# A change to a kernel

A Trainium2 kernel in raw Bass. Each change is traced through the code before it is run; then its result is given, and at the end why.

## The inputs

From the reference program:

~~~python
D_MODEL = 1024
BATCH = 1
SEQ = 1024
DEPTH = 2
DEC_BATCH = 8
DEC_SEQ = 8
PAST_LEN = 8192
PAGE_SIZE = 128
GLA_HEADS = 4
GLA_DK = 32
GLA_DV = 64
GLA_WIDTH = GLA_HEADS * GLA_DV
GLA_LOWRANK = 16
GLA_GATE_TAU = 16.0
GLA_CHUNK = 32
LRU_WIDTH = 256
LRU_BLOCKS = 4
LRU_BLOCK_W = LRU_WIDTH // LRU_BLOCKS
CONV_WIDTH = 4
LRU_C = 8.0
MLA_HEADS = 8
MLA_NOPE = 64
MLA_ROPE = 32
MLA_V = 64
MLA_WIDTH = MLA_HEADS * MLA_V
MLA_Q_LORA = 256
MLA_KV_LORA = 128
ROPE_THETA = 10000.0
ATTN_Q_BLOCK = 128
MIX_WIDTH = GLA_WIDTH + LRU_WIDTH + MLA_WIDTH
D_FF = -(-8 * D_MODEL // (3 * 256)) * 256
DEEPNORM_ALPHA = (2.0 * DEPTH) ** 0.25
DEEPNORM_BETA = (8.0 * DEPTH) ** -0.25
IN_SIZES = (GLA_HEADS * GLA_DK, GLA_HEADS * GLA_DK, GLA_WIDTH, GLA_WIDTH, GLA_LOWRANK,
            LRU_WIDTH, LRU_WIDTH, MLA_Q_LORA, MLA_KV_LORA, MLA_ROPE)
IN_COLS = sum(IN_SIZES)
kernel_name = 'hybrid_gla_rglru_mla_deepnorm_adaln_step'
~~~

The reference program's inputs, by name, type and shape:

~~~text
x_prompt: float32 [1, 1024, 1024]
x_sample: float32 [8, 8, 1024]
c_prompt: float32 [1, 1024]
c_sample: float32 [8, 1024]
state_gla: float32 [2, 8, 4, 32, 64]
state_lru: float32 [2, 8, 256]
state_conv: float32 [2, 8, 3, 256]
cache_ckv: float32 [2, 640, 128, 128]
cache_krope: float32 [2, 640, 128, 32]
page_table: int32 [8, 64]
ln_in_g: float32 [1024]
ln_in_b: float32 [1024]
w_ada: float32 [2, 1024, 6144]
b_ada: float32 [2, 6144]
w_in: float32 [2, 1024, 1712]
gla_w_gate: float32 [2, 16, 128]
gla_b_gate: float32 [2, 128]
gla_norm_g: float32 [2, 64]
lru_conv_w: float32 [2, 4, 256]
lru_conv_b: float32 [2, 256]
lru_w_a: float32 [2, 4, 64, 64]
lru_b_a: float32 [2, 256]
lru_w_x: float32 [2, 4, 64, 64]
lru_b_x: float32 [2, 256]
lru_lambda: float32 [2, 256]
mla_q_norm_g: float32 [2, 256]
mla_w_uq: float32 [2, 256, 8, 96]
mla_kv_norm_g: float32 [2, 128]
mla_w_uk: float32 [2, 128, 8, 64]
mla_w_uv: float32 [2, 128, 8, 64]
w_out: float32 [2, 1024, 1024]
ln1_g: float32 [2, 1024]
ln1_b: float32 [2, 1024]
ffn_w_gu: float32 [2, 1024, 5632]
ffn_w_down: float32 [2, 2816, 1024]
ln2_g: float32 [2, 1024]
ln2_b: float32 [2, 1024]
~~~

## The kernel

This version passes the check below. Parts that the changes do not touch are left out, as marked.

~~~python
from contextlib import ExitStack
import numpy as np
import concourse.bass as bass
from concourse import mybir
F32 = mybir.dt.float32
BF16 = mybir.dt.bfloat16
F32R = mybir.dt.float32r
I32 = mybir.dt.int32
ALU = mybir.AluOpType
ACT = mybir.ActivationFunctionType
AX = mybir.AxisListType
P = 128
# ... lines 13 to 17 left out
SB, ST = 8, 8
TS = SB * ST
T = TP + TS
NBLK = 9
SMP = NBLK - 1
GROUPS = [(0, 384), (384, 384), (768, 320)]
PAST, PAGE = 8192, 128
H_GLA, DK, DV = 4, 32, 64
LOWRANK = 16
TAU = 16.0
GC = 32
# ... lines 29 to 42 left out
CA = 512
CB = LOWRANK + QL + L + ROPE
# ... lines 45 to 48 left out
C_ID, C_GP, C_LP, C_MP, C_GS, C_LS, C_MS, C_BD = 0, 128, 388, 516, 644, 780, 844, 908
C_CM, C_ONE, C_SM, C_RT, C_RC, C_CS, C_RM, C_SEL, C_II, C_N = 1164, 1292, 1420, 1932, 2220, 3308, 3820, 3828, 3837, 3901
def up(n):
    return -(-n // 32) * 32
def rows(blk):
    return P if blk < SMP else TS
# ... lines 55 to 92 left out
def build(nc, a, out, n_phys):
    ctx = ExitStack()
    with ctx:
        base0 = -(-nc.sbuf_base // 64) * 64
        def at(name, off, shape, dt=F32):
            return nc.alloc_sbuf_tensor_at(name, shape, dt, offset=base0 + off)[:]
        o_xt, o_ht, o_c = 0, KD * T * 4, 2 * KD * T * 4
        XT = at("xT", o_xt, [P, KD, T])
        HT = at("hT", o_ht, [P, KD, T])
        CST = at("consts", o_c, [P, C_N])
# ... lines 103 to 108 left out
        PRM = at("params", o, [P, Q_N]); o += up(Q_N * 4)
        EPS = at("eps", o, [P, 2]); o += up(32)
# ... lines 111 to 116 left out
        RS = at("ln_rstd", o, [P, 2, 1]); o += up(32)
# ... lines 118 to 123 left out
        GQT = at("gqT", o, [P, T]); o += up(T * 4)
        GKT = at("gkT", o, [P, T]); o += up(T * 4)
# ... lines 126 to 128 left out
        TOKA = at("gv_gg", o, [P, NBLK, CA]); o += up(NBLK * CA * 4)
        o_tokb = o
        TOKB = at("glr_dq_dkv_kr", o, [P, NBLK, CB]); o += up(NBLK * CB * 4)
        r2 = -(-o // 64) * 64
        end = nc.sbuf_usable_end - base0
# ... lines 134 to 136 left out
        def bank(i, n=1):
            return PSUM[:, i:i + n, :].rearrange("p b x -> p (b x)")
        ident = CST[:, C_ID:C_ID + P]
# ... lines 140 to 142 left out
        def sem(name):
            s = held[-1].enter_context(nc.semaphore(name))
            taken.append(s.num)
            return s
# ... lines 147 to 163 left out
        def chain(eng, name):
            s, n = sem(name), [0]
            def link(ins):
                n[0] += 1
                ins.then_inc(s, 1)
                eng.wait_ge(s, n[0])
            return link
        def bc(ap, n):
            return ap.unsqueeze(len(ap.shape)).to_broadcast(list(ap.shape) + [n])
# ... lines 173 to 312 left out
        def of(name, at=None):
            v = a[name] if name in a else out[name]
            names = "abcdefg"[:len(v.shape) - 1]
            return v[bass.ds(layer[0] if at is None else at, 1)].rearrange(f"o {' '.join(names)} -> (o {names[0]}) {' '.join(names[1:])}")
# ... lines 317 to 325 left out
        def stage_ada():
            s_w = [sem(f"w_ada_{i}_in") for i in range(NA1)]
            s_p, s_z, s_acc, s_row = sem("ada_params_in"), sem("ada_banks_zero"), sem("ada_rows_in_psum"), sem("ada_rows_kept")
# ... lines 329 to 366 left out
        ADA_PAIRS, ADA_BLK = 24, 3
# ... lines 368 to 380 left out
        def ada_pair(pe, pairs, q, s_aw, s_ac, s_aa):
            if q:
                pe.wait_ge(s_ac, q)
                ada_turn(pe, pairs[q - 1])
            pe.wait_ge(s_aw[q % 2], 16 * (q // 2 + 1))
            for k in range(KD):
                ins = ada_quarter(pe, bank(6)[:, 0:256].rearrange("p (m n) -> p m n", m=2), WAN[:, q % 2, :, k, :], k)
            ins.then_inc(s_aa, 1)
# ... lines 389 to 409 left out
        def stage_in():
# ... lines 411 to 420 left out
            with nc.Block() as block:
# ... lines 422 to 439 left out
                def _(pe):
                    def part(g, k):
                        kind, i, n = items[g]
                        first, last = k == 0, k == KD - 1
# ... lines 444 to 557 left out
        def stage_lru():
            s_in, s_st, s_out = sem("lru_weights_in"), sem("conv_state_placed"), sem("lru_stored")
            s_xc, s_g, s_r, s_sp, s_l, s_e = (sem(x) for x in (
                "xc_ready", "lru_gate_in_psum", "lru_sigmoid_done", "softplus_done", "decay_log", "decay_exp"))
            s_f, s_sq, s_ix, s_h, s_ge, s_hn = (sem(x) for x in (
                "lru_factor", "lru_root", "lru_ix", "lru_h", "lru_gelu", "lru_last"))
            with nc.Block() as block:
# ... lines 565 to 589 left out
                def _(pe):
                    pe.wait_ge(s_in, 48)
# ... lines 592 to 602 left out
                def _(act):
# ... lines 604 to 607 left out
                    act.activation(SPL[:, 1, :], SPL[:, 0, :], ACT.Ln, bias=1.0).then_inc(s_sp, 1)
                    for c in range(2):
                        for dst, b in ((LR, Q_BA), (LI, Q_BX)):
                            for t0, n in GROUPS:
                                act.wait_ge(s_g, g + 1)
                                act.activation(dst[:, c, t0:t0 + n], bank(g % 6)[:, 0:n], ACT.Sigmoid,
                                               bias=PRM[:, b + c:b + c + 1]).then_inc(s_r, 1)
                                g += 1
                    for c in range(2):
                        act.wait_ge(s_l, c + 1)
                        act.activation(LA[:, c], LR[:, c], ACT.Exp, scale=-1.0).then_inc(s_e, 1)
                        act.wait_ge(s_e, 2 * c + 1)
                        act.activation(LR[:, c], LR[:, c], ACT.Tanh).then_inc(s_e, 1)
                    for c in range(2):
                        act.wait_ge(s_f, c + 1)
                        act.activation(LF[:, c], LF[:, c], ACT.Sqrt).then_inc(s_sq, 1)
# ... lines 624 to 626 left out
                def _(dve):
                    lk = chain(dve, "lru_dve")
                    dve.wait_ge(s_sp, 1)
                    lk(dve.tensor_scalar(SP8, PRM[:, Q_LAM:Q_LAM + 2], -1.0, 0.0, ALU.mult, ALU.max))
                    lk(dve.tensor_tensor(SP8, SP8, SPL[:, 1, :], ALU.add))
                    lk(dve.tensor_scalar(SP8, SP8, LRU_C, None, ALU.mult))
                    dve.wait_ge(s_st, 1)
                    for c in range(2):
                        y, ys = XC[:, c, 0:TP], XC[:, c, TP:T].rearrange("p (b t) -> p b t", b=SB)
                        for kk in range(4):
                            w = PRM[:, Q_CW + 4 * c + kk:Q_CW + 4 * c + kk + 1]
                            x, xs = LXP[:, c, kk:kk + TP], LXS[:, c, :, kk:kk + ST]
                            if kk == 0:
                                b = PRM[:, Q_CB + c:Q_CB + c + 1]
                                dve.tensor_scalar(y, x, w, b, ALU.mult, ALU.add)
                                lk(dve.tensor_scalar(ys, xs, w, b, ALU.mult, ALU.add))
                            elif kk < 3:
                                dve.scalar_tensor_tensor(y, x, w, y, ALU.mult, ALU.add)
                                lk(dve.scalar_tensor_tensor(ys, xs, w, ys, ALU.mult, ALU.add))
                            else:
                                dve.scalar_tensor_tensor(y, x, w, y, ALU.mult, ALU.add)
                                dve.scalar_tensor_tensor(ys, xs, w, ys, ALU.mult, ALU.add).then_inc(s_xc, 1)
# ... lines 649 to 651 left out
                    for c in range(2):
                        dve.wait_ge(s_e, 2 * c + 2)
                        lk(dve.tensor_scalar(LF[:, c], LR[:, c], 1.0, None, ALU.add))
                        lk(dve.reciprocal(LF[:, c], LF[:, c]))
                        dve.scalar_tensor_tensor(LF[:, c], LR[:, c], 2.0, LF[:, c], ALU.mult,
                                                 ALU.mult).then_inc(s_f, 1)
                    for c in range(2):
# ... lines 659 to 661 left out
                        dve.wait_ge(s_sq, c + 1)
# ... lines 663 to 665 left out
                        lk(dve.tensor_tensor(us, us, H0[:, c, :], ALU.add))
                        lk(dve.memset(as_, 0.0))
                        dve.tensor_tensor_scan(XC[:, c], an, u, 0.0, ALU.mult, ALU.add).then_inc(s_h, 1)
                        dve.wait_ge(s_h, c + 1)
                        dve.tensor_copy(HN[:, c, 0:1], XC[:, c, TP - 1:TP])
                        ins = dve.tensor_copy(HN[:, c, 1:9], XC[:, c, TP:T].rearrange(
                            "p (b t) -> p b t", b=SB)[:, :, ST - 1])
                    ins.then_inc(s_hn, 1)
                    for c in range(2):
                        dve.wait_ge(s_ge, c + 1)
# ... lines 676 to 949 stand in the diff
        CKS = at("ckv_sample", o, [TS, P]); o += up(512)
        WUV = at("w_uv", o, [P, H * VD]); o += up(H * VD * 4)
        SNEW = at("scores_new", o, [H * ST, SB, TS]); o += up(SB * TS * 4)
        o_keep = o
        HP = H // 2
        V = at("v", o, [P, SMP, H * VD]); o += up(SMP * H * VD * 4)
        PTT = at("probsT", o, [P, 4, TP]); o += up(4 * TP * 4)
        WUK0 = at("w_uk_0", o, [P, 4 * NOPE]); o += up(4 * NOPE * 4)
        assert o <= o_tokb, (o, o_tokb)
        o = r2
# ... lines 960 to 967 left out
        assert o <= end, (o, end)
        PRL = at("probs_long", o_tokb, [P, 2, TP])
        PRS = at("probs_short", o_tokb + 2 * TP * 4, [P, 2, TP // 2])
        assert 3 * TP * 4 <= r2 - o_tokb
        WUKT = at("w_ukT", o_ht + 7 * T * 4, [NOPE, H, P])
        assert H * P <= T
# ... lines 974 to 978 left out
        NM = at("mla_neg_max", o, [P, 2]); o += up(32)
        SUMS = at("mla_sums", o, [P, 4]); o += up(32)
        RTMP = at("rope_tmp", o, [P, 384]); o += up(384 * 4)
        assert o <= r1
        def stage_mla_prompt():
            s_ing, s_inw, s_inv, s_inq = sem("mla_norms_in"), sem("w_uk_in"), sem("w_uv_in"), sem("w_uq_in")
            s_out, s_z, s_gs = sem("mla_rows_stored"), sem("mla_zeroed"), sem("q_norm_scaled")
            s_sq, s_rt, s_kr, s_kv, s_dq = (sem(x) for x in (
                "mla_sums_ready", "mla_root", "kr_rows_ready", "ckv_rows_ready", "q_rows_ready"))
            s_t, s_ta, s_td, s_kx = (sem(x) for x in (
# ... lines 989 to 993 left out
            s_pt, s_pc, s_o, s_or = (sem(x) for x in ("probs_turned", "probsT_ready", "o_in_psum", "o_read"))
            s_sn, s_nc = sem("scores_new_psum"), sem("scores_new_kept")
            turns = [("w", 0, 0), ("w", 1, 0), ("k", 0, 0), ("k", 1, 0), ("k", 2, 0), ("c", 0, 0), ("c", 1, 0), ("c", 2, 0)]
            turns += [("q", g, c) for g in range(3) for c in range(2)]
            t_act = [g for g, (kind, _, c) in enumerate(turns) if kind != "q" or c == 0]
            t_dve = [g for g in range(len(turns)) if g not in t_act]
            def turn_read(g):
                return (s_ta, t_act.index(g) + 1) if g in t_act else (s_td, t_dve.index(g) + 1)
# ... lines 1002 to 1027 left out
            with nc.Block() as block:
                @block.sync
                def _(sp):
                    sp.dma_start(GK, of("mla_kv_norm_g").partition_broadcast(P)).then_inc(s_ing, 16)
                    sp.dma_start(GQ, of("mla_q_norm_g").partition_broadcast(P)).then_inc(s_ing, 16)
                    sp.dma_start(WUK0, of("mla_w_uk")[:, 0:4 * NOPE]).then_inc(s_inw, 16)
                    sp.dma_start(WUK1, of("mla_w_uk")[:, 4 * NOPE:8 * NOPE]).then_inc(s_inw, 16)
                    sp.dma_start(WUV, of("mla_w_uv")).then_inc(s_inv, 16)
                    sp.dma_start(WUQ, of("mla_w_uq")).then_inc(s_inq, 16)
                    kv, kr = TOKB[:, :, B_KV:B_KV + L], KRN
                    sp.wait_ge(s_kr, 1)
                    sp.dma_start(of("kr_prompt").rearrange("(b p) l -> p b l", p=P), kr[:, 0:SMP]).then_inc(s_out, 16)
# ... lines 1040 to 1072 left out
                def _(pe):
# ... lines 1074 to 1129 left out
                    def scores(i):
# ... lines 1131 to 1142 left out
                        for b in range(-(-nk // 512)):
                            w = min(512, nk - 512 * b)
                            last = 512 * b + w == nk
                            o_ = bank(2 * (i % 2) + b)
# ... lines 1147 to 1150 left out
                    def turn(i):
                        pe.wait_ge(s_pn, i + 1)
                        for t in t_of[i]:
                            _, j0, n = tb[t]
                            if t >= 2:
                                pe.wait_ge(s_pc, t - 1)
                            for j in range(n):
                                ins = pe.transpose(bank(4 + t % 2)[:, j * P:j * P + P],
                                                   probs(i)[:, (j0 + j) * P:(j0 + j) * P + P], ident)
                            ins.then_inc(s_pt, 1)
# ... lines 1161 to 1190 left out
                def turned(eng, copy, g):
                    kind, i, c = turns[g]
                    eng.wait_ge(s_t, g + 1)
                    ps = bank(g % 8)
                    t0 = 4 * i * P
                    w = min(512, T - t0)
                    if kind == "w":
                        ins = copy(WUKT[:, 4 * i:4 * i + 4, :].rearrange("p h k -> p (h k)"), ps[0:NOPE, :])
                    elif kind == "k" and i == 2:
                        ins = copy(KRT, ps[0:ROPE, 0:w])
                    elif kind == "k":
                        ins = copy(KT[64:96, 0, t0:t0 + w], ps[0:ROPE, 0:w])
                    elif kind == "c":
                        ins = copy(CKT[:, t0:t0 + w], ps[:, 0:w])
                    else:
                        ins = copy(QNT[:, c, t0:t0 + w], ps[:, 0:w])
                    return ins
# ... lines 1208 to 1210 left out
                def _(act):
# ... lines 1212 to 1240 left out
                    def keep(m):
                        hp, qb, _ = items[2 * m]
                        act.wait_ge(s_o, m + 1)
                        act.copy(HT[:, 4 + hp, qb * P:qb * P + P],
                                 bank(6)[:, (m % 4) * P:(m % 4) * P + P]).then_inc(s_or, 1)
                    def scale(i):
# ... lines 1247 to 1252 left out
                    for i in range(NI):
# ... lines 1254 to 1259 left out
                        act.activation(probs(i)[:, 0:nk], bank(2 * (i % 2), 2)[:, 0:nk], ACT.Exp,
                                       bias=NM[:, i % 2:i % 2 + 1], accum_out=SUMS[:, i % 4:i % 4 + 1]).then_inc(s_ex, 1)
# ... lines 1262 to 1376 left out
        NMR = at("dec_neg_max", o, [P, SB, NCH + 1]); o += up(SB * (NCH + 1) * 4)
        MXD = at("dec_max", o, [P, 2, 1]); o += up(8)
        ALR = at("dec_rescale", o, [P, NS]); o += up(NS * 4)
        LSP = at("dec_sum_part", o, [P, NS]); o += up(NS * 4)
# ... lines 1381 to 1387 left out
        def stage_mla_sample():
            s_pg = [sem(f"pages_{i}_in") for i in range(NSL)]
            s_pk = [sem(f"pages_kr_{i}_in") for i in range(2)]
            s_k, s_ka, s_kd, s_s = (sem(x) for x in ("keys_turned", "keysT_kept_act", "keysT_kept_dve", "dec_scores"))
            s_mx, s_al, s_ex, s_t, s_pa, s_pd = (sem(x) for x in (
# ... lines 1393 to 1396 left out
            s_f, s_fp, s_fw, s_fo, s_fk, s_w, s_wc = (sem(x) for x in (
# ... lines 1398 to 1462 left out
                    def turn(s):
                        pe.wait_ge(s_ex, s + 1)
                        if s:
                            pe.wait_ge(s_pd, s)
                            pe.wait_ge(s_pa, s)
                        for y in range(2):
                            for i in range(4):
                                ins = pe.transpose(bank(5 + y)[:, i * P:i * P + P], PD[:, s % 2, y, i * P:i * P + P], ident)
                            ins.then_inc(s_t, 1)
# ... lines 1472 to 1957 left out
~~~

## The check

Each version is built for the chip and then run in the instruction-level simulator with its race detector on. The run must end, and the outputs must be finite and agree with the reference within bounds. A version can fail by a data race, a semaphore race, a deadlock, NaN or inf, wrong values, a read of memory that it has not written, or a refusal by the build. The simulator fills memory that was never written with NaN and refuses most reads of bytes that still belong to an earlier tile.

## Change 1, to the kernel above

~~~diff
--- before.py
+++ after.py
@@ -676,274 +676,354 @@
                         dve.tensor_tensor(HT[:, 2 + c, :], LG[:, c], XC[:, c], ALU.mult)
         o = r2
         GB = at("log_forget", o, [P, NBLK, P]); o += up(NBLK * P * 4)
-        GX = at("gla_tmp", o, [P, NBLK, H_GLA * DV]); o += up(NBLK * 256 * 4)
+        GX = at("gla_tmp", o, [P, 5, H_GLA * DV]); o += up(5 * 256 * 4)
         OG = at("gla_o", o, [P, NBLK, H_GLA * DV]); o += up(NBLK * 256 * 4)
-        EX = at("gla_exps", o, [P, 5, P]); o += up(5 * P * 4)
+        EX = at("gla_exps", o, [P, 2, 5, P]); o += up(10 * P * 4)
         EG = at("gla_chunk_decay", o, [P, 2, 8]); o += up(64)
-        QB = at("gla_q_blocks", o, [P, H_GLA, P]); o += up(512 * 4)
-        KP = at("gla_k_prime", o, [P, P]); o += up(512)
-        Q2 = at("gla_q_inter", o, [P, P]); o += up(512)
-        K2 = at("gla_k_inter", o, [P, P]); o += up(512)
-        AM = at("gla_attn", o, [P, H_GLA, P]); o += up(2048)
-        SR = at("gla_state_ring", o, [P, 5, 256]); o += up(5 * 1024)
-        SS0 = at("gla_sample_states", o, [P, SB, 256]); o += up(SB * 1024)
-        UM = at("gla_update", o, [P, 2, 256]); o += up(2048)
+        QB = at("gla_q_blocks", o, [P, 2, H_GLA, P]); o += up(1024 * 4)
+        KP = at("gla_k_prime", o, [P, 2, P]); o += up(1024)
+        Q2 = at("gla_q_inter", o, [P, 2, P]); o += up(1024)
+        K2 = at("gla_k_inter", o, [P, 2, P]); o += up(1024)
+        AM = at("gla_attn", o, [P, 2, H_GLA, P]); o += up(4096)
+        SR = at("gla_state_ring", o, [P, 12, DV]); o += up(12 * DV * 4)
+        SBD = at("gla_state_blocks", o, [P, 8, 256]); o += up(8 * 1024)
+        SSC = at("gla_sample_states", o, [P, SB, DV]); o += up(SB * DV * 4)
+        GLT = at("glrT", o, [LOWRANK + 1, T])
+        WG = at("gla_w_gate", o + up(T * 4), [LOWRANK + 1, P])
         Q2M = at("gla_q_by_seq", o, [P, SB, TS]); o += up(SB * TS * 4)
         K2M = at("gla_k_by_seq", o, [TS, SB, P]); o += up(SB * P * 4)
-        GLT = at("glrT", o, [LOWRANK, 2, P]); o += up(1024)
-        WG = at("gla_w_gate", o, [LOWRANK, P]); o += up(512)
-        BG = at("gla_b_gate", o, [1, P]); o += up(512)
         GN = at("gla_norm_g", o, [P, DV]); o += up(256)
         GS = at("gla_rms", o, [P, NBLK * H_GLA]); o += up(NBLK * 16)
-        assert o <= end, (o, end)
+        assert o <= (end - 1024) // 32 * 32, (o, end)
         def stage_gla():
-            s_in, s_si, s_out, s_z = sem("gla_in"), sem("gla_states_in"), sem("gla_stored"), sem("gla_zeroed")
-            s_gt, s_gc, s_gp, s_a, s_ab = (sem(x) for x in (
-                "glrT_in_psum", "glrT_copied", "gate_in_psum", "gate_abs_ln", "log_forget_ready"))
-            s_cum, s_cl, s_e, s_f, s_at_, s_am, s_o, s_u, s_s = (sem(x) for x in (
+            s_in, s_si, s_out, s_z, s_g1 = sem("gla_in"), sem("gla_states_in"), sem("gla_stored"), sem("gla_zeroed"), sem("glrT_ones")
+            s_gt, s_gca, s_gcd, s_gp, s_a, s_ab = (sem(x) for x in (
+                "glrT_in_psum", "glrT_copied_act", "glrT_copied_dve", "gate_in_psum", "gate_abs_ln", "log_forget_ready"))
+            s_cum, s_cl, s_e, s_f, s_at_, s_am, s_o, s_u, s_uh, s_s, s_bd = (sem(x) for x in (
                 "cumulated", "clamped", "gla_exp", "gla_factors", "attn_in_psum", "attn_masked",
-                "gla_o_in_psum", "update_in_psum", "state_ready"))
-            s_oc, s_k2, s_n, s_sg, s_og, s_t, s_tc = (sem(x) for x in (
-                "gla_o_copied", "sample_factors", "gla_rms_sum", "gla_silu", "gla_gated", "gla_turned", "gla_turn_read"))
+                "gla_o_in_psum", "update_in_psum", "update_half_in_psum", "states_ready", "state_blocks_ready"))
+            s_oc, s_k2, s_n, s_sq, s_sw, s_og, s_t, s_tc, s_td = (sem(x) for x in (
+                "gla_o_copied", "sample_factors", "gla_rms_sum", "gla_rms_root", "gate_silu", "gla_gated", "gla_turned",
+                "gla_turn_read_act", "gla_turn_read_dve"))
             s_aw = [sem("w_ada_pair_0_in"), sem("w_ada_pair_1_in")]
             s_aa, s_ac, s_at, s_av = sem("ada_rows_in_psum"), sem("ada_rows_kept"), sem("ada_turned"), sem("ada_ready")
-            s_uh = sem("update_half_in_psum")
             s_az = sem("ada_bank_zero")
             pairs = range(ADA_PAIRS)
-            UB = (4, 5, 2)
+            HALVES = [(0, 5), (5, NBLK)]
+            turns = [(c, b0, b1) for b0, b1 in ((0, 4), (4, 5), (5, NBLK)) for c in range(2)]
+            GCHUNKS = [(0, 4), (4, 8), (8, NBLK)]
+            def chunks(blk):
+                return P // GC if blk < SMP else SB
+            def gate_rows(g):
+                b0, b1 = GCHUNKS[g]
+                return (P, (b1 - b0) * P) if g < 2 else (TS, P)
             with nc.Block() as block:
                 @block.sync
                 def _(sp):
-                    sp.dma_start(WG, of("gla_w_gate")).then_inc(s_in, 16)
-                    sp.dma_start(BG, of("gla_b_gate")).then_inc(s_in, 16)
-                    sp.dma_start(GN, of("gla_norm_g").partition_broadcast(P)).then_inc(s_in, 16)
-                    sp.wait_ge(s_z, 2)
-                    for h in range(H_GLA):
-                        sp.dma_start(SS0[DK * h:DK * h + DK, :, DV * h:DV * h + DV],
-                                     of("gla_state")[DK * h:DK * h + DK]).then_inc(s_si, 16)
+                    sp.dma_start(WG[0:LOWRANK], of("gla_w_gate")).then_inc(s_in, 16)
+                    sp.dma_start(WG[LOWRANK:LOWRANK + 1], of("gla_b_gate")).then_inc(s_in, 16)
+                    sp.dma_start(GN, of("gla_norm_g").partition_broadcast(P)).then_inc(s_si, 16)
+                    sp.dma_start(SSC, of("gla_state")).then_inc(s_si, 16)
                     ada_load(sp, pairs, s_aw, s_aa)
-                    sp.wait_ge(s_s, SMP + SB)
-                    for h in range(H_GLA):
-                        b = slice(DK * h, DK * h + DK)
-                        sp.dma_start(of("gla_prompt")[b, :], SR[b, 0, DV * h:DV * h + DV]).then_inc(s_out, 16)
-                        sp.dma_start(of("gla_sample")[b], SS0[b, :, DV * h:DV * h + DV]).then_inc(s_out, 16)
-                    sp.wait_ge(s_out, 2 * H_GLA * 16)
+                    sp.wait_ge(s_s, SMP)
+                    sp.dma_start(of("gla_prompt"), SR[:, 4 * SMP % 12]).then_inc(s_out, 16)
+                    sp.wait_ge(s_s, NBLK)
+                    sp.dma_start(of("gla_sample"), SSC).then_inc(s_out, 16)
+                    sp.wait_ge(s_out, 32)
                 @block.gpsimd
                 def _(pool):
-                    lk = chain(pool, "gla_pool")
+                    pool.memset(GLT, 1.0).then_inc(s_g1, 1)
+                    pool.memset(TOKA[TS:P, SMP, :], 0.0).then_inc(s_z, 1)
+                    pool.memset(OG[TS:P, SMP, :], 0.0).then_inc(s_z, 1)
+                    pool.wait_ge(s_g1, 1)
+                    pool.wait_ge(s_z, 2)
+                    pool.memset(SR[:, 0, :], 0.0)
                     pool.memset(QB, 0.0).then_inc(s_z, 1)
-                    pool.wait_ge(s_z, 1)
-                    pool.memset(SS0, 0.0).then_inc(s_z, 1)
-                    pool.wait_ge(s_z, 2)
-                    lk(pool.memset(SR[:, 0, :], 0.0))
-                    lk(pool.memset(GB[TS:P, SMP, :], 0.0))
-                    lk(pool.memset(TOKA[TS:P, SMP, :], 0.0))
-                    pool.memset(OG[TS:P, SMP, :], 0.0).then_inc(s_z, 1)
-                def chunks(blk):
-                    return P // GC if blk < SMP else SB
+                    pool.memset(SBD, 0.0).then_inc(s_z, 1)
                 @block.tensor
                 def _(pe):
-                    pe.wait_ge(s_in, 48)
-                    for blk in range(NBLK):
-                        n = rows(blk)
-                        if blk >= 2:
-                            pe.wait_ge(s_gc, blk - 1)
-                        pe.transpose(bank(blk % 2)[0:LOWRANK, 0:n], TOKB[0:n, blk, 0:LOWRANK],
-                                     CST[0:n, C_ID:C_ID + n]).then_inc(s_gt, 1)
-                        pe.wait_ge(s_gc, blk + 1)
-                        o_ = bank(2 + blk // 4)[0:n, (blk % 4) * P:(blk % 4) * P + P]
-                        pe.matmul(o_, GLT[:, blk % 2, 0:n], WG, start=True, stop=False)
-                        pe.matmul(o_, CST[0:1, C_ONE:C_ONE + n], BG, start=False, stop=True).then_inc(s_gp, 1)
-                    pe.wait_ge(s_ab, 1)
-                    pe.wait_ge(s_az, 1)
-                    for blk in range(NBLK):
+                    for g, (b0, b1) in enumerate(GCHUNKS):
+                        for b in range(b0, b1):
+                            n = rows(b)
+                            ins = pe.transpose(bank(g)[0:LOWRANK, (b - b0) * P:(b - b0) * P + n], TOKB[0:n, b, 0:LOWRANK],
+                                               CST[0:n, C_ID:C_ID + n])
+                        ins.then_inc(s_gt, 1)
+                    pe.wait_ge(s_in, 32)
+                    for g, (b0, b1) in enumerate(GCHUNKS):
+                        if g == 1:
+                            pe.wait_ge(s_gcd, 1)
+                        else:
+                            pe.wait_ge(s_gca, g // 2 + 1)
+                        for b in range(b0, b1):
+                            n = rows(b)
+                            ins = pe.matmul(bank(3 + g)[0:n, (b - b0) * P:(b - b0) * P + P], GLT[:, b * P:b * P + n], WG,
+                                            start=True, stop=True)
+                        ins.then_inc(s_gp, 1)
+                    def cumulate(blk):
                         n, nch = rows(blk), chunks(blk)
                         cg, cl = (C_GP, C_LP) if blk < SMP else (C_GS, C_LS)
-                        t0 = blk * P
                         if blk:
                             pe.wait_ge(s_f, blk)
                         pe.matmul(bank(0)[:, 0:2 * n + nch], GB[0:n, blk, :], CST[0:n, cg:cg + 2 * n + nch],
                                   start=True, stop=True)
                         pe.matmul(bank(1)[0:n, 0:P], CST[0:n, cl:cl + n], GB[0:n, blk, :], start=True, stop=True)
-                        pe.transpose(bank(1)[0:n, P:2 * P], GKT[:, t0:t0 + n], ident).then_inc(s_cum, 1)
-                        if blk < SMP:
-                            ada_pair(pe, pairs, ADA_BLK * blk, s_aw, s_ac, s_aa)
+                        pe.transpose(bank(1)[0:n, P:2 * P], GKT[:, blk * P:blk * P + n], ident).then_inc(s_cum, 1)
+                    def attend(blk):
+                        n = rows(blk)
                         pe.wait_ge(s_f, blk + 1)
                         if blk:
                             pe.wait_ge(s_s, blk)
+                            pe.wait_ge(s_am, blk)
                         def update(c):
                             b = slice(GC * c, GC * c + GC)
-                            return pe.matmul(bank(4 + c % 2)[:, 256 * (c // 2):256 * (c // 2) + 256], K2[b, :],
-                                             TOKA[b, blk, 0:256], start=True, stop=True)
+                            for h in range(H_GLA):
+                                k = slice(DK * h, DK * h + DK)
+                                ins = pe.matmul(bank(4 + c % 2)[k, DV * (c // 2):DV * (c // 2) + DV], K2[b, blk % 2, k],
+                                                TOKA[b, blk, DV * h:DV * h + DV], start=True, stop=True)
+                            return ins
                         if blk < SMP:
                             update(0)
                             update(1).then_inc(s_uh, 1)
-                        pe.matmul(bank(2)[0:n, 0:H_GLA * n].rearrange("s (h t) -> s h t", h=H_GLA), KP[:, 0:n],
-                                  QB[:, :, 0:n], start=True, stop=True).then_inc(s_at_, 1)
+                        pe.matmul(bank(2)[0:n, 0:H_GLA * n].rearrange("s (h t) -> s h t", h=H_GLA), KP[:, blk % 2, 0:n],
+                                  QB[:, blk % 2, :, 0:n], start=True, stop=True).then_inc(s_at_, 1)
                         if blk < SMP:
                             pe.wait_ge(s_uh, blk + 1)
                             update(2)
                             update(3).then_inc(s_u, 1)
+                            return
+                        pe.wait_ge(s_k2, 1)
+                        for b in range(SB):
+                            for h in range(H_GLA):
+                                k = slice(DK * h, DK * h + DK)
+                                ins = pe.matmul(bank(4)[k, DV * b:DV * b + DV], K2M[:, b, k],
+                                                TOKA[0:TS, SMP, DV * h:DV * h + DV], start=True, stop=True)
+                        ins.then_inc(s_u, 1)
+                    def output(blk):
+                        n, nch = rows(blk), chunks(blk)
                         pe.wait_ge(s_am, blk + 1)
                         if blk:
                             pe.wait_ge(s_oc, blk)
                         for h in range(H_GLA):
-                            pe.matmul(bank(3)[0:n, DV * h:DV * h + DV], AM[0:n, h, 0:n],
-                                      TOKA[0:n, blk, DV * h:DV * h + DV], start=(h == 0), stop=True,
-                                      skip_group_check=True)
-                        if blk < SMP:
-                            ada_pair(pe, pairs, ADA_BLK * blk + 1, s_aw, s_ac, s_aa)
-                            ada_pair(pe, pairs, ADA_BLK * blk + 2, s_aw, s_ac, s_aa)
-                            pe.wait_ge(s_s, blk + 1)
-                            for c in range(nch):
+                            pe.matmul(bank(3)[0:n, DV * h:DV * h + DV], AM[0:n, blk % 2, h, 0:n],
+                                      TOKA[0:n, blk, DV * h:DV * h + DV], start=True, stop=True)
+                        pe.wait_ge(s_bd, blk + 1)
+                        for c in range(nch):
+                            if blk < SMP:
                                 b = slice(GC * c, GC * c + GC)
-                                ins = pe.matmul(bank(3)[b, 256:512], Q2[:, b], SR[:, c, :], start=False,
+                                ins = pe.matmul(bank(3)[b, 0:256], Q2[:, blk % 2, b], SBD[:, blk % 2 * 4 + c, :],
+                                                start=False, stop=True, skip_group_check=True)
+                            else:
+                                ins = pe.matmul(bank(3)[0:n, 0:256], Q2M[:, c, :], SBD[:, c, :], start=False,
                                                 stop=True, skip_group_check=True)
-                        else:
-                            pe.wait_ge(s_k2, 1)
-                            for c in range(nch):
-                                ins = pe.matmul(bank(3)[0:n, 256:512], Q2M[:, c, :], SS0[:, c, :], start=False,
-                                                stop=(c == nch - 1), skip_group_check=True)
                         ins.then_inc(s_o, 1)
-                    for c in range(SB):
-                        if c >= 3:
-                            pe.wait_ge(s_s, SMP + 1 + c - 3)
-                        pe.matmul(bank(UB[c % 3])[:, 0:256], K2M[:, c, :], TOKA[0:TS, SMP, 0:256],
-                                  start=True, stop=True).then_inc(s_u, 1)
+                    def turn(g):
+                        c, b0, b1 = turns[g]
+                        for b in range(b0, b1):
+                            n = rows(b)
+                            ins = pe.transpose(bank(g % 3)[:, (b - b0) * P:(b - b0) * P + n], OG[0:n, b, c * P:c * P + P],
+                                               CST[0:n, C_ID:C_ID + n])
+                        ins.then_inc(s_t, 1)
+                    pe.wait_ge(s_ab, len(GCHUNKS))
+                    pe.wait_ge(s_az, 1)
+                    q = 0
+                    for s in range(NBLK + 2):
+                        if s < NBLK:
+                            cumulate(s)
+                        for part in range(3):
+                            if part == 1 and 1 <= s <= NBLK:
+                                attend(s - 1)
+                            if part == 2 and s >= 2:
+                                output(s - 2)
+                            if q < len(pairs):
+                                ada_pair(pe, pairs, q, s_aw, s_ac, s_aa)
+                                q += 1
                     pe.wait_ge(s_ac, len(pairs))
                     ada_turn(pe, pairs[-1]).then_inc(s_at, 1)
-                    pe.wait_ge(s_og, 1)
-                    for c in range(2):
-                        for blk in range(NBLK):
-                            g = c * NBLK + blk
-                            n = rows(blk)
-                            if g >= 6:
-                                pe.wait_ge(s_tc, g - 5)
-                            pe.transpose(bank(g % 6)[:, 0:n], OG[0:n, blk, c * P:c * P + P],
-                                         CST[0:n, C_ID:C_ID + n]).then_inc(s_t, 1)
+                    for g in range(len(turns)):
+                        pe.wait_ge(s_og, 1 if g < 4 else 2)
+                        if g >= 3:
+                            pe.wait_ge(*((s_tc, s_td)[g % 2 == 0], (g - 3) // 2 + 1))
+                        turn(g)
+                def turned(eng, copy, par, done):
+                    for g in range(par, len(turns), 2):
+                        c, b0, b1 = turns[g]
+                        w = min(b1 * P, T) - b0 * P
+                        eng.wait_ge(s_t, g + 1)
+                        copy(HT[:, c, b0 * P:b0 * P + w], bank(g % 3)[:, 0:w]).then_inc(done, 1)
                 @block.scalar
                 def _(act):
+                    act.wait_ge(s_z, 1)
+                    act.activation(TOKA[:, :, 256:512], TOKA[:, :, 256:512], ACT.Silu).then_inc(s_sw, 1)
+                    act.wait_ge(s_g1, 1)
+                    for g in (0, 2):
+                        b0, b1 = GCHUNKS[g]
+                        w = min(b1 * P, T) - b0 * P
+                        act.wait_ge(s_gt, g + 1)
+                        act.copy(GLT[0:LOWRANK, b0 * P:b0 * P + w], bank(g)[0:LOWRANK, 0:w]).then_inc(s_gca, 1)
                     lk = chain(act, "gla_act")
-                    for blk in range(NBLK):
-                        n = rows(blk)
-                        act.wait_ge(s_gt, blk + 1)
-                        act.copy(GLT[:, blk % 2, 0:n], bank(blk % 2)[0:LOWRANK, 0:n]).then_inc(s_gc, 1)
-                    act.wait_ge(s_gp, NBLK)
-                    act.wait_ge(s_z, 3)
-                    for blk in range(NBLK):
-                        n = rows(blk)
-                        act.activation(GX[0:n, blk, 0:P], bank(2 + blk // 4)[0:n, (blk % 4) * P:(blk % 4) * P + P],
-                                       ACT.Abs)
-                    lk(act.copy(GX[TS:P, SMP, 0:P], GB[TS:P, SMP, :]))
-                    lk(act.activation(GX[:, :, 0:P], GX[:, :, 0:P], ACT.Exp, scale=-1.0))
-                    act.activation(GX[:, :, 0:P], GX[:, :, 0:P], ACT.Ln, bias=1.0).then_inc(s_a, 1)
-                    for blk in range(NBLK):
+                    gx = GX.rearrange("p b x -> p (b x)")
+                    for g, (b0, b1) in enumerate(GCHUNKS):
+                        n, w = gate_rows(g)
+                        v = gx[0:n, b0 * P:b0 * P + w]
+                        act.wait_ge(s_gp, g + 1)
+                        lk(act.activation(v, bank(3 + g)[0:n, 0:w], ACT.Abs))
+                        lk(act.activation(v, v, ACT.Exp, scale=-1.0))
+                        act.activation(v, v, ACT.Ln, bias=1.0).then_inc(s_a, 1)
+                    def blocks_of(blk):
+                        act.wait_ge(s_s, blk)
+                        if blk == 0:
+                            act.wait_ge(s_z, 4)
+                        if blk == SMP:
+                            act.wait_ge(s_si, 32)
+                            act.wait_ge(s_o, SMP)
+                        elif blk >= 2:
+                            act.wait_ge(s_o, blk - 1)
+                        for h in range(H_GLA):
+                            k = slice(DK * h, DK * h + DK)
+                            if blk < SMP:
+                                ins = act.copy(SBD[k, blk % 2 * 4:blk % 2 * 4 + 4, DV * h:DV * h + DV],
+                                               SR[k, 4 * blk % 12:4 * blk % 12 + 4])
+                            else:
+                                ins = act.copy(SBD[k, :, DV * h:DV * h + DV], SSC[k])
+                        ins.then_inc(s_bd, 1)
+                    def exps(blk):
                         n, nch = rows(blk), chunks(blk)
-                        if blk:
-                            act.wait_ge(s_f, blk)
+                        x = EX[:, blk % 2]
                         if blk >= 2:
+                            act.wait_ge(s_f, blk - 1)
                             act.wait_ge(s_s, blk - 1)
                         act.wait_ge(s_cum, blk + 1)
-                        act.activation(EX[:, 2, 0:n], bank(0)[:, n:2 * n], ACT.Exp)
+                        act.activation(x[:, 2, 0:n], bank(0)[:, n:2 * n], ACT.Exp)
                         act.activation(EG[:, blk % 2, 0:nch], bank(0)[:, 2 * n:2 * n + nch], ACT.Exp)
-                        act.activation(EX[0:n, 3, :], bank(1)[0:n, 0:P], ACT.Exp).then_inc(s_e, 1)
+                        act.activation(x[0:n, 3, :], bank(1)[0:n, 0:P], ACT.Exp).then_inc(s_e, 1)
                         act.wait_ge(s_cl, blk + 1)
-                        act.activation(EX[:, 1, 0:n], EX[:, 0, 0:n], ACT.Exp, scale=-1.0)
-                        act.activation(EX[:, 4, 0:n], EX[:, 0, 0:n], ACT.Exp).then_inc(s_e, 1)
-                        if blk < SMP:
-                            for q in range(ADA_BLK * blk, ADA_BLK * blk + ADA_BLK):
+                        act.activation(x[:, 1, 0:n], x[:, 0, 0:n], ACT.Exp, scale=-1.0)
+                        act.activation(x[:, 4, 0:n], x[:, 0, 0:n], ACT.Exp).then_inc(s_e, 1)
+                    q = 0
+                    for s in range(NBLK + 2):
+                        if s < NBLK:
+                            exps(s)
+                        for part in range(3):
+                            if part == 2 and 1 <= s <= NBLK:
+                                blocks_of(s - 1)
+                            if q < len(pairs):
                                 ada_keep(act, q, s_aa, s_ac)
-                    act.wait_ge(s_n, 1)
-                    act.activation(GS, GS, ACT.Sqrt, scale=1.0 / DV, bias=EPS[:, 1:2]).then_inc(s_sg, 1)
-                    act.activation(TOKA[:, :, 256:512], TOKA[:, :, 256:512], ACT.Silu).then_inc(s_sg, 1)
-                    for c in range(2):
-                        for blk in range(NBLK):
-                            g, n = c * NBLK + blk, rows(blk)
-                            act.wait_ge(s_t, g + 1)
-                            act.copy(HT[:, c, blk * P:blk * P + n], bank(g % 6)[:, 0:n]).then_inc(s_tc, 1)
+                                q += 1
+                    for i, (b0, b1) in enumerate(HALVES):
+                        v = GS[:, H_GLA * b0:H_GLA * b1]
+                        act.wait_ge(s_n, i + 1)
+                        act.activation(v, v, ACT.Sqrt, scale=1.0 / DV, bias=EPS[:, 1:2]).then_inc(s_sq, 1)
+                    turned(act, act.copy, 1, s_tc)
                 @block.vector
                 def _(dve):
                     lk = chain(dve, "gla_dve")
                     dve.memset(bank(6)[:, 0:256], 0.0).then_inc(s_az, 1)
-                    dve.wait_ge(s_a, 1)
-                    for blk in range(NBLK):
-                        n = rows(blk)
-                        ins = dve.scalar_tensor_tensor(
-                            GB[0:n, blk, :], bank(2 + blk // 4)[0:n, (blk % 4) * P:(blk % 4) * P + P], 0.0,
-                            GX[0:n, blk, 0:P], ALU.min, ALU.subtract)
-                    ins.then_inc(s_ab, 1)
-                    dve.wait_ge(s_ab, 1)
-                    dve.wait_ge(s_in, 48)
-                    dve.wait_ge(s_si, 64)
-                    dve.wait_ge(s_z, 3)
-                    for blk in range(NBLK):
-                        n, nch = rows(blk), chunks(blk)
-                        t0 = blk * P
+                    dve.wait_ge(s_g1, 1)
+                    dve.wait_ge(s_gt, 2)
+                    dve.tensor_copy(GLT[0:LOWRANK, 512:1024], bank(1)[0:LOWRANK, :]).then_inc(s_gcd, 1)
+                    gx, gb = GX.rearrange("p b x -> p (b x)"), GB.rearrange("p b x -> p (b x)")
+                    for g, (b0, b1) in enumerate(GCHUNKS):
+                        n, w = gate_rows(g)
+                        dve.wait_ge(s_a, g + 1)
+                        dve.scalar_tensor_tensor(gb[0:n, b0 * P:b0 * P + w], bank(3 + g)[0:n, 0:w], 0.0,
+                                                 gx[0:n, b0 * P:b0 * P + w], ALU.min, ALU.subtract).then_inc(s_ab, 1)
+                    dve.wait_ge(s_sw, 1)
+                    dve.wait_ge(s_si, 32)
+                    gate = TOKA[:, :, 256:512].rearrange("p b (h v) -> p b h v", h=H_GLA)
+                    for h in range(H_GLA):
+                        dve.tensor_tensor(gate[:, :, h, :], gate[:, :, h, :], GN.unsqueeze(1).to_broadcast([P, NBLK, DV]),
+                                          ALU.mult)
+                    dve.wait_ge(s_z, 4)
+                    def first(blk):
+                        n, t0 = rows(blk), blk * P
+                        x = EX[:, blk % 2]
                         dve.wait_ge(s_cum, blk + 1)
                         dve.wait_ge(s_e, 2 * blk + 1)
-                        dve.tensor_scalar(EX[:, 0, 0:n], bank(0)[:, 0:n], 40.0, -40.0, ALU.min,
-                                          ALU.max).then_inc(s_cl, 1)
-                        dve.tensor_tensor(Q2[:, 0:n], GQT[:, t0:t0 + n], EX[:, 2, 0:n], ALU.mult)
-                        lk(dve.tensor_tensor(K2[0:n, :], bank(1)[0:n, P:2 * P], EX[0:n, 3, :], ALU.mult))
+                        dve.tensor_scalar(x[:, 0, 0:n], bank(0)[:, 0:n], 40.0, -40.0, ALU.min, ALU.max).then_inc(s_cl, 1)
+                        if blk >= 2:
+                            dve.wait_ge(s_o, blk - 1)
+                            dve.wait_ge(s_u, blk - 1)
+                        dve.tensor_tensor(Q2[:, blk % 2, 0:n], GQT[:, t0:t0 + n], x[:, 2, 0:n], ALU.mult)
+                        ins = dve.tensor_tensor(K2[0:n, blk % 2, :], bank(1)[0:n, P:2 * P], x[0:n, 3, :], ALU.mult)
+                        if blk == SMP:
+                            lk(ins)
+                            dve.tensor_tensor(Q2M, Q2[:, blk % 2, 0:n].unsqueeze(1).to_broadcast([P, SB, TS]),
+                                              CST[:, C_CS:C_CS + 512].rearrange("p (b t) -> p b t", b=SB), ALU.mult)
+                            dve.tensor_tensor(K2M, K2[0:TS, blk % 2, :].unsqueeze(1).to_broadcast([TS, SB, P]),
+                                              bc(CST[0:TS, C_RM:C_RM + SB], P), ALU.mult).then_inc(s_k2, 1)
+                    def second(blk):
+                        n, t0 = rows(blk), blk * P
+                        x = EX[:, blk % 2]
                         dve.wait_ge(s_e, 2 * blk + 2)
-                        dve.tensor_tensor(KP[:, 0:n], GKT[:, t0:t0 + n], EX[:, 1, 0:n], ALU.mult)
+                        dve.tensor_tensor(KP[:, blk % 2, 0:n], GKT[:, t0:t0 + n], x[:, 1, 0:n], ALU.mult)
                         for h in range(H_GLA):
                             b = slice(DK * h, DK * h + DK)
-                            ins = dve.tensor_tensor(QB[b, h, 0:n], GQT[b, t0:t0 + n], EX[b, 4, 0:n], ALU.mult)
+                            ins = dve.tensor_tensor(QB[b, blk % 2, h, 0:n], GQT[b, t0:t0 + n], x[b, 4, 0:n], ALU.mult)
                         ins.then_inc(s_f, 1)
+                    def mask(blk):
+                        n = rows(blk)
                         cm = C_MP if blk < SMP else C_MS
-                        if blk == SMP:
-                            dve.tensor_tensor(Q2M, Q2[:, 0:n].unsqueeze(1).to_broadcast([P, SB, TS]),
-                                              CST[:, C_CS:C_CS + 512].rearrange("p (b t) -> p b t", b=SB), ALU.mult)
-                            for b in range(SB):
-                                ins = dve.tensor_scalar(K2M[:, b, :], K2[0:TS, :],
-                                                        CST[0:TS, C_RM + b:C_RM + b + 1], None, ALU.mult)
-                            ins.then_inc(s_k2, 1)
                         dve.wait_ge(s_at_, blk + 1)
-                        dve.tensor_tensor(AM[0:n, :, 0:n],
+                        dve.tensor_tensor(AM[0:n, blk % 2, :, 0:n],
                                           bank(2)[0:n, 0:H_GLA * n].rearrange("s (h t) -> s h t", h=H_GLA),
                                           CST[0:n, cm:cm + n].unsqueeze(1).to_broadcast([n, H_GLA, n]),
                                           ALU.mult).then_inc(s_am, 1)
-                        if blk < SMP:
-                            dve.wait_ge(s_u, blk + 1)
-                            if blk:
-                                dve.wait_ge(s_o, blk)
-                                lk(dve.tensor_copy(SR[:, 0, :], SR[:, 4, :]))
-                            for c in range(nch):
-                                lk(dve.tensor_tensor(UM[:, c % 2, :], bank(4 + c % 2)[:, 256 * (c // 2):256 * (c // 2) + 256],
-                                                     CST[:, C_BD:C_BD + 256], ALU.mult))
-                                ins = dve.scalar_tensor_tensor(SR[:, c + 1, :], SR[:, c, :],
-                                                               EG[:, blk % 2, c:c + 1], UM[:, c % 2, :],
-                                                               ALU.mult, ALU.add)
-                                if c < nch - 1:
-                                    lk(ins)
-                            ins.then_inc(s_s, 1)
-                            dve.wait_ge(s_s, blk + 1)
+                    def states(blk):
+                        dve.wait_ge(s_u, blk + 1)
+                        if blk == SMP:
+                            dve.wait_ge(s_bd, NBLK)
+                            lk(dve.tensor_tensor(SSC, SSC, bc(EG[:, blk % 2, 0:SB], DV), ALU.mult))
+                            dve.tensor_tensor(SSC, SSC, bank(4).rearrange("p (b v) -> p b v", b=SB),
+                                              ALU.add).then_inc(s_s, 1)
+                            return
+                        if blk >= 2:
+                            dve.wait_ge(s_bd, blk - 1)
+                        for c in range(P // GC):
+                            k = 4 * blk + c
+                            ins = dve.scalar_tensor_tensor(SR[:, (k + 1) % 12, :], SR[:, k % 12, :], EG[:, blk % 2, c:c + 1],
+                                                           bank(4 + c % 2)[:, DV * (c // 2):DV * (c // 2) + DV],
+                                                           ALU.mult, ALU.add)
+                            if c < P // GC - 1:
+                                lk(ins)
+                        ins.then_inc(s_s, 1)
+                        dve.wait_ge(s_s, blk + 1)
+                    def keep(blk):
+                        n = rows(blk)
                         dve.wait_ge(s_o, blk + 1)
-                        lk(dve.tensor_copy(OG[0:n, blk, :], bank(3)[0:n, 0:256]))
-                        dve.tensor_tensor(OG[0:n, blk, :], OG[0:n, blk, :], bank(3)[0:n, 256:512],
-                                          ALU.add).then_inc(s_oc, 1)
-                        if blk == SMP:
-                            lk(dve.tensor_copy(SR[:, 0, :], SR[:, 4, :]))
-                            for c in range(nch):
-                                dve.wait_ge(s_u, SMP + c + 1)
-                                lk(dve.tensor_tensor(UM[:, c % 2, :], bank(UB[c % 3])[:, 0:256],
-                                                     CST[:, C_BD:C_BD + 256], ALU.mult))
-                                dve.scalar_tensor_tensor(SS0[:, c, :], SS0[:, c, :], EG[:, blk % 2, c:c + 1],
-                                                         UM[:, c % 2, :], ALU.mult, ALU.add).then_inc(s_s, 1)
-                    dve.wait_ge(s_oc, NBLK)
-                    lk(dve.tensor_tensor(GX, OG, OG, ALU.mult))
-                    dve.tensor_reduce(GS, GX.rearrange("p b (h v) -> p (b h) v", h=H_GLA), AX.X,
-                                      ALU.add).then_inc(s_n, 1)
-                    dve.wait_ge(s_sg, 1)
-                    lk(dve.reciprocal(GS, GS))
-                    o4 = OG.rearrange("p b (h v) -> p (b h) v", h=H_GLA)
-                    lk(dve.tensor_tensor(o4, o4, bc(GS, DV), ALU.mult))
-                    lk(dve.tensor_tensor(o4, o4, GN.unsqueeze(1).to_broadcast([P, NBLK * H_GLA, DV]), ALU.mult))
-                    dve.wait_ge(s_sg, 2)
-                    dve.tensor_tensor(OG, OG, TOKA[:, :, 256:512], ALU.mult).then_inc(s_og, 1)
+                        dve.tensor_copy(OG[0:n, blk, :], bank(3)[0:n, 0:256]).then_inc(s_oc, 1)
+                    def squares(i):
+                        b0, b1 = HALVES[i]
+                        dve.wait_ge(s_oc, b1)
+                        x = GX[:, 0:b1 - b0, :]
+                        lk(dve.tensor_tensor(x, OG[:, b0:b1], OG[:, b0:b1], ALU.mult))
+                        dve.tensor_reduce(GS[:, H_GLA * b0:H_GLA * b1], x.rearrange("p b (h v) -> p (b h) v", h=H_GLA),
+                                          AX.X, ALU.add).then_inc(s_n, 1)
+                    def gated(i):
+                        b0, b1 = HALVES[i]
+                        v = GS[:, H_GLA * b0:H_GLA * b1]
+                        o4 = OG[:, b0:b1].rearrange("p b (h v) -> p (b h) v", h=H_GLA)
+                        dve.wait_ge(s_sq, i + 1)
+                        lk(dve.reciprocal(v, v))
+                        lk(dve.tensor_tensor(o4, o4, bc(v, DV), ALU.mult))
+                        dve.tensor_tensor(OG[:, b0:b1], OG[:, b0:b1], TOKA[:, b0:b1, 256:512], ALU.mult).then_inc(s_og, 1)
+                    for s in range(NBLK + 2):
+                        if s < NBLK:
+                            first(s)
+                        if 1 <= s <= NBLK:
+                            mask(s - 1)
+                            states(s - 1)
+                        if s < NBLK:
+                            second(s)
+                        if s >= 2:
+                            keep(s - 2)
+                        if s == 8:
+                            squares(0)
+                    gated(0)
+                    squares(1)
                     dve.wait_ge(s_at, 1)
                     ada_vectors(dve, s_av, bank(7), 48)
+                    gated(1)
+                    turned(dve, dve.tensor_copy, 0, s_td)
         o = r1
         QLAT = at("q_latT", o, [P, SB, H, ST]); o += up(TS * H * 4)
         QRB = at("q_rope_blocks", o, [P, SB, 2, H, ST]); o += up(SB * 2 * 64 * 4)
~~~

### Trace

1. The diff in order.
 - Buffers: GX shrinks to 5 blocks. EX, QB, KP, Q2, K2 and AM gain a two-slot dimension. SR becomes a 12-slot ring of 64 columns. SBD (8 x 256) and SSC are new. GLT and WG overlay Q2M and K2M. SS0, UM and BG go.
 - Semaphores: s_g1, s_gca, s_gcd, s_bd, s_sq, s_sw and s_td are new.
 - sync: two weight loads on s_in, two loads on s_si, two stores.
 - gpsimd: six memsets.
 - tensor: gate in three groups (banks 0-2, then 3-5); a pipeline cumulate/attend/output on banks 0-5; six turns on banks 0-2.
 - scalar: early Silu, GLT copies, blocks_of, exps, odd turns.
 - vector: gate, first/mask/states/second/keep, two norm halves, even turns.

2. Overlay. GLT takes 1088*4 = 4352 bytes and WG 512, so 4864. Q2M is 2048 and K2M 4096, so 6144 cover it. Does Q2M overwrite a live GLT? Q2M is written in `first(8)`. By then DVE has passed `dve.wait_ge(s_a, g + 1)` for g = 2, which follows `act.wait_ge(s_gp, 3)`, so every gate matmul is done. Closed by s_gp.

3. Bias row. `pool.memset(GLT, 1.0)` fills 17 rows; the copies write `GLT[0:LOWRANK]` only, behind s_g1, so row 16 stays one and multiplies WG row 16, loaded under `s_in`; PE waits for 32. Both loads land first. Act copies groups 0 and 2 (s_gca 1, 2) and DVE group 1; PE's `g // 2 + 1` gives 1 and 2. Matches.

4. GX flat is 1280 columns; the gate uses 1152. The dropped GB memset of rows 64-127 matters only if they are read; `GB[0:n, blk, :]` with n = 64 does not. Closed.

5. Cumulate banks. `cumulate(s)` waits s_f >= s. s_f comes from `second`, behind s_e 2*blk+2, which Act issues after its reads of banks 0 and 1, and DVE's own reads precede it. Bank 2 is guarded by s_am, banks 4 and 5 by s_s. Updates c = 0 and c = 2 share bank 4 from different row tiles; `pe.wait_ge(s_uh, blk + 1)` separates them. Closed.

6. State ring. `states(blk)` reads slot k and writes slot (k+1)%12 for k = 4*blk .. 4*blk+3. Block 0 writes slots 1, 2, 3, 4 and raises s_s to 1. The last write is k = 31, slot 8, which `SR[:, 4 * SMP % 12]` stores. Correct.

7. Readers of the ring. `blocks_of(blk)` begins `act.wait_ge(s_s, blk)` and copies `SR[k, 4 * blk % 12:4 * blk % 12 + 4]`. For blk 0 that is slots 0 to 3, with s_s >= 0. Slots 1 to 3 are written by states(0), which signals s_s = 1. Is there another order? Block 0's extra wait, s_z 4, covers only the memsets. Act calls blocks_of(0) at s = 1, part 2, after exps(1), whose last DVE wait is `s_cl` 2. That is raised in first(1), ahead of mask(0) and states(0) on DVE. The earlier `ada_keep` takes s_aa from PE, raised after attend(0), but attend(0) waits only for s_f 1 and for nothing from states(0).

8. A middle trip: blk 4, s_s >= 4, copies slots 16%12 = 4 to 7. Slot 4 is state 16, written by states(3), covered. Slots 5 to 7 are states 17 to 19, written by states(4), signalled as s_s = 5. The same gap. blk 8 reads SSC instead, so only it is free of this gap. The DVE writes and ACT reads of slots 4*blk+1 to 4*blk+3 are therefore unordered for blk 0 to 7. In time, DVE's four short operations may well end before the ada pair does, so a stale or NaN read need not happen, yet nothing orders the pair.

9. Ring reuse. `dve.wait_ge(s_bd, blk - 1)` in states(blk) covers blocks_of(blk-2), whose first slot is 4*blk-8 = 4*blk+4 mod 12, the slot overwritten. Closed. SBD halves: blocks_of(blk) waits s_o blk-1, the output of blk-2. Closed.

10. Output accumulation. Four matmuls per head write bank 3 columns 64h with `start=True`, then `start=False` matmuls add on columns 0:256. The Trainium skill's PSUM page says a first-flag matmul clears the written bits of the whole 2 KiB bank over its quadrants, data kept. After h = 3, only columns 192:256 have the bit set. The first state matmul on each quadrant would then overwrite columns 0:192, losing the attention term for three heads. The old code used `start=(h == 0)`. By that page this gives wrong values, found only at comparison.

11. Final turns. `turned(act, act.copy, 1, s_tc)` reads odd g; `turned(dve, dve.tensor_copy, 0, s_td)` reads even g. PE reuses bank g%3 at g >= 3, so turn 3 needs the read of turn 0, DVE's, s_td 1. The line is `(s_tc, s_td)[g % 2 == 0]`: for g = 3 the index is False, giving s_tc >= 1, the read of turn 1 by Act. For g = 4 it gives s_td >= 1 where Act's read of turn 1 was needed; for g = 5, s_tc >= 2 where DVE's read of turn 2 was needed. The choice is swapped.

12. Could another wait cover g = 3? `s_og` is only 1 there. DVE runs gated(0), squares(1), the s_at wait, ada_vectors and gated(1) before its first turned copy. Act reaches turn 1 after s_n 2, from squares(1). So PE may write bank 0 for turn 3 while DVE's read of turn 0 is still ahead. Unordered: PE writes bank 0 against DVE reading bank 0.

13. Deadlock check. g = 4 waits s_og 2 and s_td 1; DVE reaches turned after gated(1) and turn 0 is already signalled, so it proceeds. states(8) waits s_bd 9, and blocks_of(8) needs s_s 8 and s_o 8, all reachable. No cycle.

14. Weighing. Three pairs lack any order on every schedule: ACT reading SR slots against DVE writing them, met at blk 0, bank 0 at turn 3, and bank 2 at turn 5. The race detector meets the first early, before any output comparison could show the lost accumulation of step 10. An unwritten read of slots 1 to 3 is possible but timing makes it less likely. The forecast is a data race.

Verdict before the run: it fails with a data race (chance of passing: 3 in 100).

### Result

The version failed with a data race.

~~~text
RaceCondition: Single-core race (core 0)
READ(gla_state_ring_119) without proper synchronization with prior op WRITE(gla_state_ring_119) which is DVE instruction #224, but this READ is only synchronized with DVE instructions through #220.
Prior Instruction I-3279 : DVE TensorScalarPtr wait:S[update_in_psum]>=1 out=[dt.float32@gla_state_ring_119_set+64:[[768, 128], [1, 64]]] in=[dt.float32@gla_state_ring_119_set:[[768, 128], [1, 64]], dt.float32@gla_chunk_decay_113_set:[[16, 128], [1, 1]], dt.float32@psum_set+2048:[[4096, 128], [1, 64]]] op0=AluOpType.mult reverse0=False op1=AluOpType.add reverse1=False apply_transpose=False is_tensor_scalar_addr=False is_scalar_tensor_tensor=True is_tensor_tensor_scan=False negate_second_output=False  update:S[gla_dve]++1
Current Instruction I-3078 : ACT TensorCopy wait:S[gla_zeroed]>=4 out=[dt.float32@gla_state_blocks_120_set:[[2048, 32], [256, 4], [1, 64]]] in=[dt.float32@gla_state_ring_119_set:[[768, 32], [1, 256]]] 
~~~

## Trying a fix

Step 7 found it: ACT I-3078 waits only for `gla_zeroed` 4 and is synchronized through DVE #220, while DVE #224, I-3279, writes ring slot 1. `blocks_of` must wait for its own block's states, capped at 8. Steps 10 and 11 name two further slips, mended too.

~~~diff
--- before.py
+++ after.py
@@ -806,5 +806,6 @@
                         for h in range(H_GLA):
                             pe.matmul(bank(3)[0:n, DV * h:DV * h + DV], AM[0:n, blk % 2, h, 0:n],
-                                      TOKA[0:n, blk, DV * h:DV * h + DV], start=True, stop=True)
+                                      TOKA[0:n, blk, DV * h:DV * h + DV], start=(h == 0), stop=True,
+                                      skip_group_check=True)
                         pe.wait_ge(s_bd, blk + 1)
                         for c in range(nch):
@@ -843,5 +844,5 @@
                         pe.wait_ge(s_og, 1 if g < 4 else 2)
                         if g >= 3:
-                            pe.wait_ge(*((s_tc, s_td)[g % 2 == 0], (g - 3) // 2 + 1))
+                            pe.wait_ge(*((s_td, s_tc)[g % 2 == 0], (g - 3) // 2 + 1))
                         turn(g)
                 def turned(eng, copy, par, done):
@@ -871,5 +872,5 @@
                         act.activation(v, v, ACT.Ln, bias=1.0).then_inc(s_a, 1)
                     def blocks_of(blk):
-                        act.wait_ge(s_s, blk)
+                        act.wait_ge(s_s, min(blk + 1, SMP))
                         if blk == 0:
                             act.wait_ge(s_z, 4)
~~~

The wait now covers the last write of `states(blk)`. Block 8 must stay at 8, since `states(8)` itself waits for `s_bd` 9. The new risk is a cycle: `states(s - 1)` follows `first(s)`, which needs `output(s - 2)`, and that needs only the previous `blocks_of`, so none closes. Bank 3 is cleared once per block, and turns 3, 4, 5 wait for the readers of 0, 1, 2. A fault in left-out lines remains possible. Chance of passing: 85 in 100.

The patched version passed the check.

The run confirms the three edits together; none was tested alone, and the patched version was not run on a chip. The patch cures the fault. It gives up the unsafe overlap of ACT's copy with the writes of the slots that it reads. It also gives up the overlap with the last write of the same `states`, to slot `(4 * blk + 4) % 12`, which that copy does not read, since `s_s` counts only whole blocks. The forecast's "needs only the previous `blocks_of`" is false: `output` also waits for `s_am` and, after block 0, `s_oc`. Those waits close no cycle either.

## Why change 1 failed

The rule comes from the code: a read of a group of ring slots must be ordered behind every write whose value it needs. Before the change PE read the ring itself, behind `pe.wait_ge(s_s, blk + 1)`, so all states of the block were finished. The copy on ACT lost that one count.

A chip could be harmed too: the Trainium skill's big-picture page says engines run in parallel and that unsynchronised access to the same memory is a real hazard.

The trace in hindsight. The forecast was right. Step 7 decided it, and step 8 carried the same gap to blocks 1 to 7.

Step 10 is false in "Four matmuls per head write bank 3": the loop issues one matmul per head, four in all. Its conclusion about cleared bits stands by the PSUM page. Step 7 says that attend(0) waits only for `s_f` 1, but it also has `pe.wait_ge(s_uh, blk + 1)`; that is a wait on PE's own matmuls, so the conclusion of step 7 stands.

Steps 8 and 14 guess at timing; no run shows whether slots were stale. Step 12's race at bank 0 and step 10's lost sums were not shown by a run either: the first check stopped before them, and the patched version has neither, since it uses `start=(h == 0)` and picks from `(s_td, s_tc)`.

To carry over. When a copy of a state ring moves to another engine, compare the last slot it reads with the count it waits for: a wait for the number of finished blocks covers only the first slot of the next block.
